# A change to a kernel

A Trainium2 kernel in Tile. Each change is traced through the code before it is run; then its result is given, and at the end why.

## The inputs

From the reference program:

~~~python
D_MODEL = 2048
BATCH = 1
SEQ = 256
DEPTH = 1
MLA_HEADS = 16
MLA_Q_RANK = 512
MLA_KV_RANK = 256
MLA_NOPE_DIM = 128
MLA_ROPE_DIM = 64
MLA_V_DIM = 128
ROPE_THETA = 10000.0
SWA_Q_HEADS = 32
SWA_KV_HEADS = 4
SWA_HEAD_DIM = 64
SWA_GROUP = SWA_Q_HEADS // SWA_KV_HEADS
WINDOW = 128
BLOCK = 128
REL_BUCKETS = 32
REL_MAX_DIST = 128
D_FF = 5632
CONV_WIDTH = 3
N_BRANCHES = 2
EPS = 1e-6
MLA_WIDTH = MLA_HEADS * MLA_V_DIM
SWA_WIDTH = SWA_Q_HEADS * SWA_HEAD_DIM
SWA_KV_WIDTH = SWA_KV_HEADS * SWA_HEAD_DIM
IN_SPLITS = (MLA_Q_RANK, MLA_KV_RANK, MLA_ROPE_DIM, SWA_WIDTH, SWA_KV_WIDTH, SWA_KV_WIDTH, N_BRANCHES * D_MODEL)
IN_COLS = MLA_Q_RANK + MLA_KV_RANK + MLA_ROPE_DIM + SWA_WIDTH + 2 * SWA_KV_WIDTH + N_BRANCHES * D_MODEL
kernel_name = "hybrid_mla_swa_gated_convffn"
_drawn_inputs = setup_inputs
def setup_inputs(seed: int = 0) -> dict:
    key = jax.random.key(seed)
    ks = jax.random.split(key, 24)
    L = DEPTH
    f32 = jnp.float32
    def w(k, shape, fan_in):
        return jax.random.normal(k, shape, f32) * fan_in ** -0.5
    def gain(k, shape):
        return 1.0 + 0.05 * jax.random.normal(k, shape, f32)
    return {
        "x": jax.random.normal(ks[0], (BATCH, SEQ, D_MODEL), f32),
        "norm_mix_pre": gain(ks[1], (L, D_MODEL)),
        "norm_mix_post": gain(ks[2], (L, D_MODEL)),
        "norm_ffn_pre": gain(ks[3], (L, D_MODEL)),
        "norm_ffn_post": gain(ks[4], (L, D_MODEL)),
        "w_in": w(ks[5], (L, D_MODEL, IN_COLS), D_MODEL),
        "mla_q_norm": gain(ks[6], (L, MLA_Q_RANK)),
        "mla_w_q_up": w(ks[7], (L, MLA_Q_RANK, MLA_HEADS * (MLA_NOPE_DIM + MLA_ROPE_DIM)), MLA_Q_RANK),
        "mla_kv_norm": gain(ks[8], (L, MLA_KV_RANK)),
        "mla_w_kv_up": w(ks[9], (L, MLA_KV_RANK, MLA_HEADS * (MLA_NOPE_DIM + MLA_V_DIM)), MLA_KV_RANK),
        "swa_sinks": jax.random.normal(ks[10], (L, SWA_Q_HEADS), f32),
        "rel_bias_table": 0.5 * jax.random.normal(ks[11], (REL_BUCKETS, SWA_Q_HEADS), f32),
        "w_o_mla": w(ks[12], (L, MLA_WIDTH, D_MODEL), MLA_WIDTH),
        "w_o_swa": w(ks[13], (L, SWA_WIDTH, D_MODEL), SWA_WIDTH),
        "w_out": w(ks[14], (L, D_MODEL, D_MODEL), D_MODEL),
        "ffn_w_up": w(ks[15], (L, D_MODEL, 2 * D_FF), D_MODEL),
        "ffn_conv_w": w(ks[16], (L, CONV_WIDTH, D_FF), CONV_WIDTH),
        "ffn_conv_b": 0.01 * jax.random.normal(ks[17], (L, D_FF), f32),
        "ffn_w_down": w(ks[18], (L, D_FF, D_MODEL), D_FF),
    }
def setup_inputs(seed=0):
    import zlib
    import numpy as np
    out = dict(_drawn_inputs(seed))
    spreads = {}
    factors = {'ffn_conv_b': 8.0}
    for name, (base, spread) in spreads.items():
        noise = np.random.default_rng([zlib.crc32(name.encode()), seed]).standard_normal(out[name].shape)
        drawn = base * np.exp(spread * noise) if base else spread * noise
        out[name] = __import__('jax').numpy.asarray(drawn.astype(out[name].dtype))
    for name, factor in factors.items():
        out[name] = (out[name] * factor).astype(out[name].dtype)
    return out
~~~

## The kernel

This version passes the check below. Parts that the changes do not touch are left out, as marked.

~~~python
import math
from collections import defaultdict
from contextlib import ExitStack
import numpy as np
import concourse.bass as bass
import concourse.tile as tile
from concourse import mybir
from concourse.masks import make_identity
F32 = mybir.dt.float32
F32R = mybir.dt.float32r
BF16 = mybir.dt.bfloat16
I32 = mybir.dt.int32
# ... lines 13 to 15 left out
P = 128
D = 2048
S = 256
NT = 2
KT = D // P
# ... lines 21 to 35 left out
def trunk_layer(ctx, tc, x, g_mix_post, g_ffn_post, w_in, w_q, w_kv, sinks, wo_a, wo_b, w_out, w_up, w_down,
                head_cols, conv_cols, bands, rope_tab, out):
    nc = tc.nc
    vec, act, pe, pool = nc.vector, nc.scalar, nc.tensor, nc.gpsimd
    def open_pool(name, bufs=1, **kw):
# ... lines 41 to 43 left out
    pacc = ctx.enter_context(tc.tile_pool(name="pacc", bufs=4, space=PS))
# ... lines 45 to 47 left out
    base = ctx.enter_context(tc.tile_pool(name="base", bufs=1))
    ring = ctx.enter_context(tc.tile_pool(name="ring", bufs=RING))
    def sb(pl, shape, name, dt=F32, tag=None, bufs=None):
        return pl.tile(shape, dt, name=name, tag=tag or name, **({"bufs": bufs} if bufs else {}))
# ... lines 52 to 91 left out
            raw = ring.tile([P, 1024], F32, name=f"raw{i}", tag="raw", bufs=RAW)
# ... lines 93 to 112 left out
        for _, f in sorted(steps.pop(now[0], ()), key=lambda e: e[0]):
# ... lines 114 to 120 left out
        return [pacc.tile([P, 512], F32, name=f"acc{tag}_{i}_{t}", tag="acc") for t in range(NT)]
# ... lines 122 to 125 left out
    def gemm(xh, xl, w, k0, nk, c0, n, split=None, extra=None, apart=None, rest=None):
        kc = 1024 // n if n in (256, 512) else 2
        acc = new_acc("g")
        todo = []
        cuts = list(range(0, nk, kc)) + [nk]
        for ci, (k, ke) in enumerate(zip(cuts[:-1], cuts[1:])):
# ... lines 132 to 134 left out
            for j in range(kk):
                kt = k + j
                wh, wl = hi[:, j * n:(j + 1) * n], lo[:, j * n:(j + 1) * n]
                for t in range(NT):
                    def go(kt=kt, t=t, wh=wh, wl=wl):
                        xs = [x_(k0 + kt)[:, t * P:(t + 1) * P] for x_ in (xh, xl)]
                        if apart is not None and t == 1 and kt >= apart:
                            mm3(acc[t][:, 0:256], *xs, wh[:, 0:256], wl[:, 0:256], False, kt == nk - 1)
                            rest.append(lambda: mm3(rest[0][:, 0:256], *xs, wh[:, 256:512], wl[:, 256:512], kt == apart, kt == nk - 1))
                        else:
                            mm3(acc[t][:, :n], *xs, wh, wl, kt == 0, kt == nk - 1)
                    if split is not None and t == 1 and ci >= split:
                        todo.append(go)
# ... lines 148 to 150 left out
        return acc, todo
    def gemm_t(xs, w, nk, c0, acc):
        for k in range(0, nk, 4):
# ... lines 154 to 156 left out
            def high():
                for n, (hi, _) in enumerate(ws):
# ... lines 159 to 164 left out
            def low():
                for n, (_, lo) in enumerate(ws):
# ... lines 167 to 185 left out
        vec.tensor_tensor(y, y, t, op=ALU.mult)
        vyy()
        vec.tensor_scalar(u, t, 0.375, -1.25, op0=ALU.mult, op1=ALU.add)
        vec.tensor_tensor(u, u, t, op=ALU.mult)
        vec.scalar_tensor_tensor(y, u, 1.875, y, op0=ALU.add, op1=ALU.mult)
        return y
    def split_to(hi, lo, src, scale=None):
        if scale is None:
            act.copy(hi, src)
            vec.tensor_tensor(lo, src, hi.bitcast(F32), op=ALU.subtract)
        else:
            act.activation(hi, src, AF.Copy, scale=scale)
            vec.scalar_tensor_tensor(lo, src, scale, hi.bitcast(F32), op0=ALU.mult, op1=ALU.subtract)
# ... lines 199 to 218 left out
    def head():
        kv = [pss.tile([P, 512], F32, name=f"acckv{t}", tag="s") for t in range(NT)]
        qa = [pacc.tile([P, 512], F32, name=f"accq{t}", tag="acc") for t in range(NT)]
# ... lines 222 to 224 left out
        order = lambda k: (slice(512, 1024), slice(0, 512)) if k < 3 else (slice(0, 1024),)
# ... lines 226 to 242 left out
        def conv(k):
            raw, hi, lo = ws[k]
            parts = order(k)
            if k == 0:
                parts = (slice(512, 768), slice(768, 1024), slice(0, 512))
# ... lines 248 to 260 left out
        def square(p):
            if p == 0:
                act.activation(xcol[0][:, 0:256], gx[:, 40:296], AF.Square)
                act.activation(xcol[0][:, 256:512], xcol[0][:, 256:512], AF.Square)
                return
            to = xcol[p if p < 6 else p - 5]
            act.activation(to, xcol[p], AF.Square)
            vec.tensor_tensor(xcol[0], xcol[0], to, op=ALU.add)
            if p == 7:
                vec.tensor_tensor(xcol[0][:, 0:256], xcol[0][:, 0:256], xcol[0][:, 256:512], op=ALU.add)
        def norm():
# ... lines 272 to 274 left out
            vec.tensor_scalar(v1, ps[:, 0:NT], 1.0 / D, EPS, op0=ALU.mult, op1=ALU.add)
# ... lines 276 to 278 left out
        def products(k):
# ... lines 280 to 282 left out
            def mm(a, x_, w_, t, c=None, start=False, stop=False):
                c = c or slice(0, 512)
                pe.matmul(o(a)[t][:, c], xs[x_][t], w_[:, 512 * a + c.start:512 * a + c.stop], start=start, stop=stop)
            if k == 0:
                for x_ in range(2):
                    for c in (slice(0, 256), slice(256, 512)):
# ... lines 289 to 292 left out
                for c in (slice(0, 256), slice(256, 512)):
# ... lines 294 to 303 left out
            else:
                for a in (1, 0):
                    for t in range(NT):
                        for n, (x_, w_) in enumerate(((0, hi), (0, lo), (1, hi))):
# ... lines 308 to 319 left out
        for k in range(1, KT):
# ... lines 321 to 329 left out
            if 5 <= k < 13:
                square(k - 5)
# ... lines 332 to 346 left out
    def kv_evac(acc):
        for t in range(NT):
            kk = sb(lpool, [P, 4, 2, 64], f"kd{t}", tag="stg0", bufs=2)
            a3 = acc[t].rearrange("p (a b) -> p a b", b=64)
            act.activation(kk[:, :, 0, :], a3[:, 0:4, :], AF.Copy, scale=r1[:, t:t + 1])
# ... lines 352 to 379 left out
        pt = pacc.tile([P, 512], F32R, name=f"xp{u}", tag="acc")
# ... lines 381 to 387 left out
    def p_transpose(p, dst, tag):
        pt = pst.tile([P, 512], F32, name=f"pt{tag}", tag="t")
        for j, c in enumerate((2, 0, 1)):
            pe.transpose(pt[:, j * P:(j + 1) * P], p[:, c * P:(c + 1) * P], ident)
        split_to(dst[0], dst[1], pt[:, 0:384])
    def swa_unit(u, t0):
# ... lines 394 to 402 left out
        def score(i):
# ... lines 404 to 410 left out
            vec.tensor_tensor_reduce(p[:, P:384], sp[:, 256:512], bias[:, P:384], op0=ALU.add, op1=ALU.min, scale=-1.0, scalar=-NEG, accum_out=mx[:, i, 1:2])
            vec.tensor_tensor_reduce(p[:, 0:P], p[:, 0:P], sp[:, 0:P], op0=ALU.add, op1=ALU.min, scale=-1.0, scalar=-NEG, accum_out=mx[:, i, 0:1])
# ... lines 413 to 422 left out
        def expo(i):
            pb = st["p"]
            for t, (a, b) in enumerate(((0, 128), (128, 384))):
                act.activation(pb[:, i, a:b], pb[:, i, a:b], AF.Exp, bias=st["mx"][:, i, t:t + 1], scale=-1.0,
                               accum_out=st["sm"][:, i, t:t + 1])
        def norm():
# ... lines 429 to 431 left out
            for i in range(2):
                for t, (a, b) in enumerate(((0, 128), (128, 384))):
                    if i:
                        act.activation(pb[:, i, a:b], pb[:, i, a:b], AF.Copy, scale=sm[:, i, t:t + 1])
# ... lines 436 to 441 left out
        def pv():
# ... lines 443 to 453 left out
            for j in range(2):
                c = slice(j * 256, (j + 1) * 256)
# ... lines 456 to 478 left out
    def gate_b(j):
        acc, _ = gemm(XH, XL, w_in, 0, KT, C_GB + 512 * j, 512)
        tb = []
        for t in range(NT):
            g = stg(f"tb{j}_{t}", j)
            act.activation(g, acc[t], AF.Tanh, scale=rh[:, t:t + 1])
# ... lines 485 to 491 left out
    def latent(acc, n, goff, hi_t, lo_t, name, into=None):
        lat, ss = [], sb(base, [P, NT], f"{name}_ss")
        for t in range(NT):
            l = into[t] if into else stg(f"{name}{t}", 1)
            act.activation(l[:, :n], acc[t][:, :n], AF.Copy, scale=r1[:, t:t + 1])
            act.activation(acc[t][:, :n], l[:, :n], AF.Square, accum_out=ss[:, t:t + 1])
# ... lines 498 to 503 left out
        def tr(p):
# ... lines 505 to 508 left out
            for j in range(2):
                c = slice(j * 256, (j + 1) * 256)
# ... lines 511 to 516 left out
        vec.tensor_tensor(dst, src, b(c, 64), op=ALU.mult)
        vec.tensor_tensor(tmp[:, :, 0:32], src[:, :, 32:64], b(s[:, 0:32], 32), op=ALU.mult)
        vec.tensor_tensor(tmp[:, :, 32:64], src[:, :, 0:32], b(s[:, 32:64], 32), op=ALU.mult)
        vec.tensor_tensor(dst, dst, tmp, op=ALU.add)
    acc, _ = gemm(XH, XL, w_in, 0, KT, 0, 512)
# ... lines 522 to 525 left out
    acc, _ = gemm(XH, XL, w_in, 0, KT, C_KV, KVR + ROPE)
    krd = [stg(f"kr{t}", 1) for t in range(NT)]
    for t in range(NT):
        v3 = krd[t][:, 256:512].rearrange("p (a b) -> p a b", b=64)
        act.activation(v3[:, 0, :], acc[t][:, KVR:KVR + ROPE], AF.Copy, scale=r1[:, t:t + 1])
# ... lines 531 to 544 left out
        acc, _ = gemm(OH, OL, wo_b, 0, KT, 512 * j, 512)
# ... lines 546 to 577 left out
        pt = pacc.tile([P, 512], F32R, name=f"qrT{u}", tag="acc")
# ... lines 579 to 584 left out
    def heads2(of, name, u, w, cols, nk, ch, cl, scale):
# ... lines 586 to 595 left out
        of[u] = sb(p2, [P, 2, 512], f"{name}{u}", F32R, tag=name, bufs=2)
        split_to(of[u][:, 0, :], of[u][:, 1, :], ps, scale)
# ... lines 598 to 603 left out
    def v_proj(r):
        hi, lo = wchunk(wkv5[:, :, 4 * r:4 * r + 4, 1, :], [2, 4, 128])
        v_of[r] = [sb(p2, [P, NT, 512], f"v{part}{r}", F32R, tag="mv" + part, bufs=2) for part in "hl"]
        for t in range(NT):
            ps = pss.tile([P, 512], F32, name=f"v{r}_{t}", tag="s")
            for k in range(2):
                c = slice(k * 512, (k + 1) * 512)
                mm3(ps, CKH(k)[:, t * P:(t + 1) * P], CKL(k)[:, t * P:(t + 1) * P], hi[:, c], lo[:, c], k == 0, k == 1)
            split_to(v_of[r][0][:, t, :], v_of[r][1][:, t, :], ps)
    def mla_unit(u, t0):
        st = {}
        def score(i):
# ... lines 616 to 620 left out
            cs = slice(i * 256, (i + 1) * 256)
            q, k, xr = qn_of[u], kn_of[u], xr_of[u]
            o, qs = sp[:, 0:256], slice(i * 256 + P, (i + 1) * 256)
            for n, (w, v_) in enumerate(((q[:, 0, qs], k[:, 0, cs]), (q[:, 0, qs], k[:, 1, cs]), (q[:, 1, qs], k[:, 0, cs]),
                                         (xr[:, qs], krx[:, 0, :]), (xr[:, qs], krx[:, 1, :]))):
                pe.matmul(o, w, v_, start=n == 0, stop=n == 4)
            o, qs = sp[:, 256:512].rearrange("p (a b) -> p a b", a=2), slice(i * 256, i * 256 + P)
            kk = k[:, :, i * 256:i * 256 + P]
            for n, (w, v_) in enumerate(((q[:, 0, qs], kk), (q[:, 1, qs], kk), (xr[:, qs], krx[:, :, 0:P]))):
# ... lines 630 to 632 left out
            vec.tensor_tensor_reduce(p1_, sp[:, 0:256], mask2, op0=ALU.add, op1=ALU.min, scale=-1.0, scalar=-NEG, accum_out=mx[:, i, 1:2])
            vec.tensor_tensor(p0, sp[:, 256:384], causal, op=ALU.add)
            vec.tensor_tensor_reduce(p0, p0, sp[:, 384:512], op0=ALU.add, op1=ALU.min, scale=-1.0, scalar=-NEG, accum_out=mx[:, i, 0:1])
            act.activation(p1_, p1_, AF.Exp, bias=mx[:, i, 1:2], scale=-1.0, accum_out=sm[:, i, 1:2])
            act.activation(p0, p0, AF.Exp, bias=mx[:, i, 0:1], scale=-1.0, accum_out=sm[:, i, 0:1])
        def norm():
            pb, sm = st["p"], st["sm"]
            vec.reciprocal(sm, sm)
            for i in range(2):
                for t, (a, b) in enumerate(((0, 128), (128, 384))):
# ... lines 643 to 648 left out
        def pv(i):
            po = pacc.tile([P, 512], F32, name=f"mpo{u}_{i}", tag="acc")
# ... lines 651 to 660 left out
            s_ = slice(i * 256, (i + 1) * 256)
# ... lines 662 to 682 left out
    for j in range(4):
        acc, _ = gemm(XH, XL, w_in, 0, KT, C_GA + 512 * j, 512)
        for t in range(NT):
            g = stg(f"ta{j}_{t}", j)
            act.activation(g, acc[t], AF.Tanh, scale=rh[:, t:t + 1])
# ... lines 688 to 695 left out
    MH_, ML_ = pair_view(mth), pair_view(mtl)
    sb(p3, [P, 16], "pad_c")
    es6, p6 = open_pool("p6")
# ... lines 699 to 718 left out
    gpost = sb(p6, [P, D], "gpost", tag="gp")
    def load_gpost(j):
        c = slice(j * 512, (j + 1) * 512)
# ... lines 722 to 730 left out
        acc, _ = gemm(AH, AL, wo_a, 0, KT, 512 * j, 512)
# ... lines 732 to 737 left out
    yg = [[sb(p6, [P, 512], f"yg_{t}_{j}", tag="f" + "ab"[t], bufs=4) for j in range(4)] for t in range(NT)]
    W_BLOCKS = [(512 * j, 512) for j in range(4)]
    ssy = [sb(p3, [P, 4], f"ssy{t}") for t in range(NT)]
    jk = lambda name: sb(p6, [P, 512], name, tag="jk", bufs=1)
    def y_evac(acc, b, t):
        c0, n = W_BLOCKS[b]
        j, o = c0 // 512, c0 % 512
        act.activation(jk(f"yj{b}_{t}")[:, :n], acc[t][:, :n], AF.Square, accum_out=ssy[t][:, b:b + 1])
# ... lines 746 to 749 left out
    HH, HL = (lambda k: HS(k)[:, 0:256]), (lambda k: HS(k)[:, 256:512])
    ssh = [sb(p3, [P, 4], f"ssh{t}") for t in range(NT)]
    rf = [None, None]
    def resid(t):
        with tc.high_priority(200):
            v = sb(p3, [P, 1], f"vy{t}")
            vec.tensor_reduce(v, ssy[t], axis=AX.X, op=ALU.add)
            vec.tensor_scalar(v, v, 1.0 / D, EPS, op0=ALU.mult, op1=ALU.add)
            r = rsqrt(v, 1, f"ry{t}", p3)
        for j in range(4):
# ... lines 760 to 764 left out
            ts = slice(t * P, (t + 1) * P)
            for i in range(4):
                k = 4 * j + i
                act.activation(HH(k)[:, ts], pt[:, i * P:(i + 1) * P], AF.Copy, scale=gmat[:, 16 + k:17 + k])
# ... lines 769 to 772 left out
    def x2_norm(t):
        for j in range(4):
            act.activation(jk(f"xj{t}_{j}"), x2[t][j], AF.Square, accum_out=ssh[t][:, j:j + 1])
        v = sb(p3, [P, 1], f"vh{t}")
        vec.tensor_reduce(v, ssh[t], axis=AX.X, op=ALU.add)
        vec.tensor_scalar(v, v, 1.0 / D, EPS, op0=ALU.mult, op1=ALU.add)
        r = rsqrt(v, 1, f"rf{t}", p3)
        rf[t] = r
    def x2_rows():
        pr = pst.tile([P, 512], F32, name="rfT", tag="t")
        for t in range(NT):
            rb = sb(p6, [P, P], f"rfb{t}", tag="uu", bufs=3)
            vec.tensor_copy(rb, rf[t][:, 0:1].to_broadcast([P, P]))
            pe.transpose(pr[:, t * P:(t + 1) * P], rb, ident)
        row = sb(p3, [P, 256], "rfrow")
        act.copy(row, pr[:, 0:256])
        return row
    for b in range(4):
        c0, n = W_BLOCKS[b]
        last = b == 3
        acc, todo = gemm(MH_, ML_, w_out, 0, KT, c0, n, split=0 if last else None, extra={i: (px,) for i in range(EXTRA)} if last else None)
        if b == 0:
            es4.close()
            es8, p8 = open_pool("p8")
        if last:
            y_evac(acc, b, 0)
            resid(0)
            for f in todo:
                f()
            y_evac(acc, b, 1)
        else:
            for t in range(NT):
                y_evac(acc, b, t)
    first_extra = {0: (p8,)} | {i + 1: (px,) for i in range(EXTRA)}
    first_extra[EXTRA + 2] = (None, p8)
    resid(1)
    gT, dsum = [[], []], []
    GH, GL = pair_view(gT[0]), pair_view(gT[1])
    def conv_sum(a, cc, k):
        w0, w1, w2, cb_ = (cvT[:, 44 * q + k:44 * q + k + 1] for q in range(4))
        act.activation(cc, a, AF.Identity, scale=w2, bias=cb_)
        vec.scalar_tensor_tensor(cc[:, 1:256], a[:, 0:255], w1, cc[:, 1:256], op0=ALU.mult, op1=ALU.add)
        vec.scalar_tensor_tensor(cc[:, 2:256], a[:, 0:254], w0, cc[:, 2:256], op0=ALU.mult, op1=ALU.add)
    def conv_gelu(st, k):
        cc, g = st[k % 4], st["g"][k % 4]
        uu = sb(p6, [P, 256], f"uu{k}", tag="uu", bufs=3)
        act.activation(uu, cc, AF.Square, scale=math.sqrt(0.044715))
        vec.scalar_tensor_tensor(uu, uu, 1.0, cc, op0=ALU.add, op1=ALU.mult)
        act.activation(uu, uu, AF.Tanh, scale=GELU_C)
        vec.scalar_tensor_tensor(g, uu, 1.0, cc, op0=ALU.add, op1=ALU.mult)
        vec.tensor_tensor(g, g, rfrow[0], op=ALU.mult)
    def pair(name):
        a = sb(p6, [P, 512], name, tag="fa", bufs=4)
        return a[:, 0:256], a[:, 256:512]
    def join(a, acc):
        act.copy(a, acc[:, 256:512])
        vec.tensor_tensor(a, a, acc[:, 0:256], op=ALU.add)
    def conv_first(sa, k, st):
        pt = pacc.tile([P, 512], F32, name=f"fT{k}", tag="acc")
        for t in range(NT):
            pe.transpose(pt[:, t * P:(t + 1) * P], sa[t][:, (k % 4) * P:(k % 4 + 1) * P], ident)
        _, st[k % 4] = pair(f"ca{k}")
        conv_sum(pt[:, 0:256], st[k % 4], k)
    def conv_next(acc, k, st):
        a, st[k % 4] = pair(f"ca{k}")
        join(a, acc)
        vec.tensor_tensor(a, a, rfrow[0], op=ALU.mult)
        conv_sum(a, st[k % 4], k)
    def conv_b(acc, k, st, slot):
        b, _ = pair(f"cb{k}")
        g = st["g"][k % 4]
        join(b, acc)
        vec.scalar_tensor_tensor(g, g, 0.5, b, op0=ALU.mult, op1=ALU.mult)
        i = slot // 2
        if i not in seven[k // 24]:
            split_to(GH(slot), GL(slot), g)
        elif slot % 2:
            gs = st["gs"][k % 4 // 2]
            a11, a21, a12, a22 = (gs[:, c * P:c * P + P] for c in range(4))
            sf = sb(p6, [P, 512], f"sf{k}", tag="fa", bufs=4)
            s1, s2, s4 = (sf[:, c * P:c * P + P] for c in range(3))
            vec.tensor_tensor(s1, a21, a22, op=ALU.subtract)
            vec.tensor_tensor(a21, a11, a21, op=ALU.subtract)
            vec.tensor_tensor(s2, a11, s1, op=ALU.subtract)
            vec.tensor_tensor(s4, a12, s2, op=ALU.subtract)
# ... lines 858 to 864 stand in the diff
        gs = [sb(p6, [P, 512], f"gg{c}_{i}", tag="fb", bufs=4) for i in range(2)]
        st = {"gs": gs, "g": [gs[i // 2][:, (i % 2) * 256:(i % 2) * 256 + 256] for i in range(4)]}
        if first:
            acc, todo = gemm(HH, HL, w_up, 0, KT, 512 * c, 512, split=0, extra=first_extra)
            for f in todo:
                f()
            x2_norm(0)
            x2_norm(1)
            sa = []
            for t in range(NT):
                a = sb(p6, [P, 512], f"fa{t}", tag="fa", bufs=4)
                act.activation(a, acc[t], AF.Copy, scale=rf[t][:, 0:1])
                sa.append(a)
            rfrow.append(x2_rows())
            drain()
            es8.close()
            esx.close()
            es7, p7 = open_pool("p7")
            for q, part in enumerate("hl"):
                gT[q][:] = [slot_a(i, part) if i < 8 else sb(p7, [P, 512], f"g{part}{i}", F32R) for i in range(12)]
            sums[:] = [[sb(p7, [P, 384], f"sum{part}{i}", F32R) for part in "hl"] for i in range(4)]
            pair7[:] = [sb(p7, [P, 1024], f"pair7{i}") for i in "ab"]
            dsum[:] = [[sb(p7, [P, 512], f"ds{t}_{j}") for j in range(4)] for t in range(NT)]
            for i in range(4):
                at(now[0] + 1 + i, lambda i=i: conv_first(sa, 4 * c + i, st))
        else:
            acc = [pacc.tile([P, 512], F32, name=f"acca{c}_{i}", tag="acc") for i in range(4)]
            gemm_t(HS, w_up, KT, 512 * c, acc)
            for i in range(4):
                at(now[0] + i, lambda i=i: conv_next(acc[i], 4 * c + i, st))
        for i in range(4):
            at(now[0] + (5, 7, 8, 9)[i], lambda i=i: conv_gelu(st, 4 * c + i))
        acb = [(pss, pst)[i // 2].tile([P, 512], F32, name=f"accb{c}_{i}", tag="st"[i // 2]) for i in range(4)]
        gemm_t(HS, w_up, KT, DFF + 512 * c, acb)
        for i in range(4):
            at(now[0] + (0, 1, 2, 4)[i], lambda i=i: conv_b(acb[i], 4 * c + i, st, slot0 + i))
        return es7 if first else None
    es7 = ffn_up(0, 0, first=True)
    raw7 = sb(p6, [P, D], "raw7", tag="gp")
    for c in range(1, 6):
        ffn_up(c, 4 * c)
    def down7(half, k0, orders, ended, apart=None, rest=None):
        n7 = seven[half]
        todo = [[], []]
        jobs = []
        def block(J, order, last):
            st = {"acc": None, "prod": {}}
            begun = set()
            src = lambda k: w_down[(k0 + k) * P:(k0 + k + 1) * P, 1024 * J:1024 * J + 1024]
            cut = lambda w, c: [w_[:, c * 512:c * 512 + 512] for w_ in w]
            def mm(o, a, b, stop, cols=slice(0, 512)):
                if st["acc"] is None:
                    st["acc"] = [pacc.tile([P, 512], F32, name=f"accd{half}{J}_{i}", tag="acc") for i in range(4)]
                start = o not in begun
                begun.add(o)
                into = st["acc"][o] if isinstance(o, int) else rest[0] if o == "rest" else st["prod"][o]
                mm3(into[:, 0:cols.stop - cols.start], *a, *(w_[:, cols] for w_ in b), start, stop)
            def plain(ks, end):
                ws = {}
                def conv():
                    for k in ks:
                        ws[k] = wchunk(src(k), [1024])
                def run():
                    for o in range(4):
                        for k in ks:
                            t, c = divmod(o, 2)
                            def go(k=k, o=o, t=t, c=c):
                                xs = [x_(k)[:, t * P:t * P + P] for x_ in (GH, GL)]
                                stop = end and k % 2 == 1
                                w = cut(ws[k], c)
                                if last and apart is not None and o == 3 and k >= apart + 1:
                                    mm(3, xs, w, stop, slice(0, 256))
                                    rest.append(lambda: mm("rest", xs, w, stop, slice(256, 512)))
                                else:
                                    mm(o, xs, w, stop)
                            if last and apart is not None and t and k >= apart:
                                todo[c].append(go)
                            else:
                                go()
                    for _ in ks:
                        tick()
                    if end:
                        ended(J, st["acc"])
                jobs.append((len(ks), conv, run))
            def products(i, stop):
                w, tag = {}, f"{half}{J}{i}"
                e, o = raw7[:, 0:1024], raw7[:, 1024:2048]
                b11, b12, b21, b22 = e[:, 0:512], e[:, 512:1024], o[:, 0:512], o[:, 512:1024]
                parts = lambda n: [ring.tile([P, 1024], F32R, name=f"w{part}{n}{tag}", tag="w" + part) for part in ("hi", "lo")]
                (t1, t3), (t2, t4) = ([p_[:, c * 512:c * 512 + 512] for c in range(2)] for p_ in pair7)
                def conv_rows():
                    nc.sync.dma_start(e, src(2 * i))
                    nc.sync.dma_start(o, src(2 * i + 1))
                    w["e"] = [sb(p6, [P, 512], f"we{part}{tag}", F32R, tag="fa", bufs=4) for part in "hl"]
                    split_to(*w["e"], b11)
                    w["o"] = parts("o")
                    split_to(*w["o"], o)
                    b12x2 = b12.unsqueeze(1).to_broadcast([P, 2, 512])
                    r4 = raw7.rearrange("p (a b) -> p a b", a=4)
                    vec.tensor_tensor(pair7[0].rearrange("p (a b) -> p a b", a=2), r4[:, 0:4:3, :], b12x2, op=ALU.add)
                    vec.tensor_tensor(t2, t1, b22, op=ALU.add)
                def conv_sums():
                    w["x"] = parts("x")
                    act.copy(w["x"][0], pair7[0])
                    vec.tensor_tensor(t4, t2, b21, op=ALU.add)
                    vec.tensor_tensor(w["x"][1], pair7[0], w["x"][0].bitcast(F32), op=ALU.subtract)
                    w["y"] = parts("y")
                    split_to(*w["y"], pair7[1])
                a11, s3, a12, a22 = ([g[i][:, c * P:c * P + P] for g in gT] for c in range(4))
                s1, s2, s4 = ([g[:, c * P:c * P + P] for g in sums[i]] for c in range(3))
                def run_rows():
                    if not st["prod"]:
                        for n, (pl, tg) in {"p1": (pss, "s"), "p6": (pss, "s"), "p7": (pst, "t"), "q5": (pst, "t")}.items():
                            st["prod"][n] = pl.tile([P, 512], F32, name=f"{n}d{half}{J}", tag=tg)
                    mm("p1", a11, w["e"], stop)
                    mm(0, a12, cut(w["o"], 0), False)
                    mm(1, s4, cut(w["o"], 1), False)
                    tick()
                def run_sums():
                    mm("q5", s1, cut(w["x"], 0), stop)
                    mm("p7", s3, cut(w["x"], 1), stop)
                    mm("p6", s2, cut(w["y"], 0), stop)
                    mm(2, a22, cut(w["y"], 1), False)
                    if stop:
                        joined()
                    tick()
                jobs.append((1, conv_rows, run_rows))
                jobs.append((2, conv_sums, run_sums))
            def joined():
                d = [dsum[o // 2][2 * J + o % 2] for o in range(4)]
                prod = st["prod"]
                n = now[0]
                tt = lambda *a_, op: (lambda: vec.tensor_tensor(*a_, op=op))
                if half == 0:
                    act.copy(d[0], prod["p1"])
                    for i, f in enumerate((tt(d[1], prod["p6"], d[0], op=ALU.subtract), tt(d[2], d[1], prod["p7"], op=ALU.subtract),
                                           tt(d[1], d[1], prod["q5"], op=ALU.add), tt(d[3], d[2], prod["q5"], op=ALU.add))):
                        at(n + 1 + i // 2, f)
                    return
                e = [sb(p6, [P, 512], f"e{i}_{J}", tag="fb", bufs=4) for i in range(3)]
                act.copy(e[0], prod["p1"])
                for i, f in enumerate((tt(e[1], prod["p6"], e[0], op=ALU.subtract), tt(e[2], e[1], prod["p7"], op=ALU.subtract),
                                       tt(d[1], d[1], prod["q5"], op=ALU.add), tt(d[3], d[3], prod["q5"], op=ALU.add),
                                       tt(d[1], d[1], e[1], op=ALU.add), tt(d[2], d[2], e[2], op=ALU.subtract),
                                       tt(d[3], d[3], e[2], op=ALU.add), tt(d[0], d[0], e[0], op=ALU.add))):
                    at(n + 1 + i // 2, f)
            end7 = [i for i in order if i in n7][-1]
            for i in order:
                if i in n7:
                    products(i, i == end7)
                elif i == order[-1] and not (last and apart is not None):
                    plain((2 * i, 2 * i + 1), True)
                else:
                    plain((2 * i,), False)
                    plain((2 * i + 1,), i == order[-1])
        for J, order in orders:
            block(J, order, J == orders[-1][0])
        out_, held = 0, 0
        for n, _, run in jobs:
            while out_ < len(jobs) and held + jobs[out_][0] <= RING:
                held += jobs[out_][0]
                jobs[out_][1]()
                out_ += 1
            run()
            held -= n
        return todo
# ... lines 1031 to 1036 stand in the diff
    by_hand = {mybir.EngineType.DVE, mybir.EngineType.Activation, mybir.EngineType.PE}
    done = []
    with tc.manual_schedule(engines=by_hand):
        down7(0, 0, ((0, [4, 5, 6, 7, 0, 8, 1, 9, 2, 10, 3, 11]), (1, [4, 0, 5, 6, 1, 7, 2, 8, 3, 9, 10, 11])),
              lambda J, acc: done.append(acc) if J else kept(J, acc))
    kept(1, done[0])
    for c in range(6, 11):
        ffn_up(c, 4 * (c - 6))
    gpost2 = [sb(base, [P, 512], f"bh{j}") for j in range(4)]
    x2[:] = [[sb(base, [P, 512], f"bl{4 * t + j}") for j in range(4)] for t in range(NT)]
    for j in range(4):
        at(now[0] + 6 + j, lambda j=j: pin(nc.sync.dma_start(gpost2[j], g_ffn_post[512 * j:512 * j + 512].partition_broadcast(P))))
        for t in range(NT):
            at(now[0] + 22 + 2 * j + t, lambda t=t, j=j: pin(nc.sync.dma_start(x2[t][j], x2_d[t, j])))
    ssz = [sb(p3, [P, 5], f"ssz{t}") for t in range(NT)]
    before = [sb(p3, [P, 1], f"before{t}") for t in range(NT)]
    def z_evac(acc, b, t, copied=False):
        z = sb(p6, [P, 512], f"z{b}_{t}", tag="fb", bufs=4)
        if copied:
            act.copy(z, acc)
        def total():
            vec.tensor_tensor(z, dsum[t][b], z if copied else acc, op=ALU.add)
        def scaled():
            jt = sb(p6, [P, 512], f"zj{b}_{t}", tag="jk", bufs=1)
            act.activation(jt, z, AF.Square, scale=D ** -0.5, accum_out=ssz[t][:, b:b + 1])
            vec.scalar_tensor_tensor(dsum[t][b], z, -0.5, gpost2[b], op0=ALU.mult, op1=ALU.mult)
        if copied:
            at(now[0] + b + t, total)
            at(now[0] + 1 + b + t, scaled)
        else:
            total()
            scaled()
# ... lines 1069 to 1086 stand in the diff
        act.activation(u, mean, AF.Sqrt, bias=part)
        vec.tensor_tensor(v, mean, part, op=ALU.add)
# ... lines 1089 to 1098 stand in the diff
            return
        for o in range(4):
            z_evac(acc[o], o % 2, o // 2, copied=True)
        at(now[0] + 8, lambda: pin(act.activation(first, ssz[0][:, 0:1], AF.Sqrt)))
# ... lines 1103 to 1125 stand in the diff
RING = 5
WARM = 28
EXTRA = 3
RAW = 3
def _rope_table():
    inv = np.float32(10000.0) ** (-np.arange(0, ROPE, 2, dtype=np.float32) / np.float32(ROPE))
    ang = np.arange(S, dtype=np.float32)[:, None] * inv[None, :].astype(np.float32)
    c, s = np.cos(ang).astype(np.float32), np.sin(ang).astype(np.float32)
    full = np.stack([np.concatenate([c, c], 1), np.concatenate([-s, s], 1)], 1)
    return np.concatenate([full * np.float32(SC_MLA), full], 1).astype(np.float32)
def _bands(table):
    rows = np.full((SH, 384), NEG, np.float32)
    for n in range(128):
        if n < 16:
            b = n
        else:
            b = min(31, 16 + int(np.float32(np.log(np.float32(n) / np.float32(16))) / np.float32(math.log(8)) * np.float32(16)))
        rows[:, 128 + n] = table[b]
    q, k = np.arange(P)[:, None], np.arange(P)[None, :]
    own, prev = 128 + q - k, 256 + q - k
    full = rows[:, np.concatenate([own, prev, own], 1)]
    return np.ascontiguousarray(full.reshape(SH // 2, 2, P, 384).transpose(0, 2, 1, 3))
def _columns(*rows):
    return np.ascontiguousarray(np.concatenate([np.asarray(r).reshape(-1, P).T for r in rows], 1))
_INS = ["x", "norm_mix_post", "norm_ffn_post", "w_in", "mla_w_q_up", "mla_w_kv_up", "swa_sinks", "w_o_mla", "w_o_swa",
        "w_out", "ffn_w_up", "ffn_w_down"]
def kernel(**inputs):
    import concourse.bacc as _bacc
    from concourse.bass_utils import run_bass_kernel_spmd as _run
    nc = _bacc.Bacc("TRN2", target_bir_lowering=False, num_devices=1)
    arrays, args = {}, []
    given = {k: np.asarray(v) for k, v in inputs.items()}
    laid = {
        "head_cols": np.ascontiguousarray(np.concatenate([
            _columns(given["norm_mix_pre"], given["norm_ffn_pre"], given["mla_q_norm"], given["mla_kv_norm"]),
            np.zeros((P, 2), np.float32),
            given["x"][0].T.reshape(KT, P, S).transpose(1, 0, 2).reshape(P, KT * S)], 1)),
        "conv_cols": _columns(given["ffn_conv_w"], given["ffn_conv_b"]),
        "bands": _bands(given["rel_bias_table"]),
        "rope_tab": _rope_table(),
    }
    for name in _INS + list(laid):
        a = np.ascontiguousarray(laid[name] if name in laid else given[name])
        arrays[f"in_{name}_dram"] = a
        ap = nc.dram_tensor(f"in_{name}_dram", a.shape, mybir.dt.from_np(a.dtype), kind="ExternalInput").ap()
        args.append(ap if name in laid else ap[0])
    o = nc.dram_tensor("out_0_dram", (1, S, D), F32, kind="ExternalOutput").ap()
    with tile.TileContext(nc) as tc:
        with ExitStack() as ctx:
            trunk_layer(ctx, tc, *args, o[0])
    r = _run(nc, [arrays], core_ids=[0])
    return r.results[0]["out_0_dram"]
~~~

## The check

Each version is built for the chip and then run in the instruction-level simulator with its race detector on. The run must end, and the outputs must be finite and agree with the reference within bounds. A version can fail by a data race, a semaphore race, a deadlock, NaN or inf, wrong values, a read of memory that it has not written, or a refusal by the build. The simulator fills memory that was never written with NaN and refuses most reads of bytes that still belong to an earlier tile. Tile gives a tile its slot at its first write; tiles of one tag take their slots in the order in which the code first writes them, while other ready work may be reordered; a deadlock over slots is found when the kernel is built.

## Change 1, to the kernel above

~~~diff
--- before.py
+++ after.py
@@ -858,7 +858,7 @@
             split_to(gT[0][i], gT[1][i], gs)
             split_to(*sums[i], sf[:, 0:384])
     rfrow = []
-    seven = [range(4), range(2)]
+    seven = [range(4), range(3)]
     sums = []
     pair7 = []
     def ffn_up(c, slot0, first=False):
@@ -1031,6 +1031,9 @@
     def kept(J, acc):
         for o in range(4):
             d = dsum[o // 2][2 * J + o % 2]
+            if J and o % 2:
+                vec.tensor_tensor(d, acc[o], d, op=ALU.add)
+                continue
             c = sb(p6, [P, 512], f"c{J}_{o}", tag="fb", bufs=4)
             act.copy(c, acc[o])
             at(now[0] + o // 2, lambda d=d, c=c, o=o: vec.tensor_tensor(d, c, d, op=ALU.subtract if o == 2 else ALU.add))
@@ -1069,18 +1072,6 @@
     def blocks_before(t):
         vec.tensor_reduce(before[t], ssz[t][:, 0:3], axis=AX.X, op=ALU.add)
         vec.tensor_scalar(before[t], before[t], EPS, None, op0=ALU.add)
-    def z_evac_apart(acc, rest):
-        z = sb(p6, [P, 512], "z3_1", tag="fb", bufs=4)
-        jt = sb(p6, [P, 512], "zj3_1", tag="jk", bufs=1)
-        vec.tensor_tensor(z, dsum[1][3], acc, op=ALU.add)
-        for h, mean in enumerate((ssz[1][:, 3:4], ssz[1][:, 4:5])):
-            c = slice(256 * h, 256 * h + 256)
-            if h:
-                vec.tensor_tensor(z[:, c], z[:, c], rest[:, 0:256], op=ALU.add)
-            act.activation(jt[:, c], z[:, c], AF.Square, scale=D ** -0.5, accum_out=mean)
-            vec.scalar_tensor_tensor(dsum[1][3][:, c], z[:, c], -0.5, gpost2[3][:, c], op0=ALU.mult, op1=ALU.mult)
-            if h == 0:
-                vec.tensor_tensor(before[1], before[1], mean, op=ALU.add)
     def finish(t, mean):
         part = before[t][:, 0:1]
         v, r, u = (sb(p3, [P, 1], f"rz{n}{t}") for n in "vyu")
@@ -1089,10 +1080,12 @@
         vec.reciprocal(r, u)
         vec.scalar_tensor_tensor(u, v, r[:, 0:1], r, op0=ALU.mult, op1=ALU.mult)
         vec.scalar_tensor_tensor(r, u, -3.0, r, op0=ALU.add, op1=ALU.mult)
-        for n, (j, a, b) in enumerate(((0, 0, 256), (1, 0, 512), (2, 0, 512), (3, 0, 512), (0, 256, 512))):
+        def piece(n):
+            j, a, b = ((0, 0, 256), (1, 0, 512), (2, 0, 512), (3, 0, 512), (0, 256, 512))[n]
             d = dsum[t][j][:, a:b]
             vec.scalar_tensor_tensor(d, d, r[:, 0:1], x2[t][j][:, a:b], op0=ALU.mult, op1=ALU.add)
             (nc.scalar if t and n % 2 else nc.sync).dma_start(out[t * P:(t + 1) * P, j * 512 + a:j * 512 + b], d)
+        return piece
     def half_done(J, acc):
         if J:
             done.append(acc)
@@ -1103,23 +1096,52 @@
     done.clear()
     rest = [None]
     with tc.manual_schedule(engines=by_hand):
-        todo = down7(1, 24, ((0, [2, 3, 4, 5, 0, 6, 1, 7, 8, 9]), (1, [2, 0, 3, 4, 1, 5, 6, 7, 8, 9])), half_done, 15, rest)
+        todo = down7(1, 24, ((0, [3, 4, 5, 6, 0, 7, 1, 8, 2, 9]), (1, [3, 0, 4, 1, 5, 2, 6, 7, 8, 9])), half_done, 15, rest)
         rest[0] = pss.tile([P, 512], F32, name="accrest", tag="s")
         acc = done[0]
-        z_evac(acc[0], 2, 0)
+        def total(o):
+            z = sb(p6, [P, 512], f"z{o}_last", tag="fb", bufs=4)
+            vec.tensor_tensor(z, dsum[o // 2][2 + o % 2], acc[o], op=ALU.add)
+            return z
+        def square(z, o, c=slice(0, 512), mean=None):
+            jt = sb(p6, [P, 512], f"zj{o}_{c.start}", tag="jk", bufs=1)
+            mean = ssz[o // 2][:, 2 + o % 2:3 + o % 2] if mean is None else mean
+            act.activation(jt[:, c], z[:, c], AF.Square, scale=D ** -0.5, accum_out=mean)
+        def scaled(z, o, c=slice(0, 512)):
+            j = 2 + o % 2
+            vec.scalar_tensor_tensor(dsum[o // 2][j][:, c], z[:, c], -0.5, gpost2[j][:, c], op0=ALU.mult, op1=ALU.mult)
+        z0 = total(0)
+        square(z0, 0)
+        z1 = total(1)
+        square(z1, 1)
+        scaled(z0, 0)
         blocks_before(0)
-        z_evac(acc[1], 3, 0)
-        finish(0, ssz[0][:, 3:4])
+        scaled(z1, 1)
+        piece = finish(0, ssz[0][:, 3:4])
+        for n in range(3):
+            piece(n)
         for f in todo[0]:
             f()
-        z_evac(acc[2], 2, 1)
-        blocks_before(1)
+        z2 = total(2)
+        square(z2, 2)
         for f in todo[1]:
             f()
         for f in rest[1:]:
             f()
-        z_evac_apart(acc[3], rest[0])
-    finish(1, ssz[1][:, 4:5])
+        piece(3)
+        z3 = total(3)
+        first_half, second = slice(0, 256), slice(256, 512)
+        square(z3, 3, first_half)
+        blocks_before(1)
+        scaled(z2, 2)
+        vec.tensor_tensor(z3[:, second], z3[:, second], rest[0][:, 0:256], op=ALU.add)
+        square(z3, 3, second, ssz[1][:, 4:5])
+        vec.tensor_tensor(before[1], before[1], ssz[1][:, 3:4], op=ALU.add)
+        piece(4)
+        scaled(z3, 3)
+        piece = finish(1, ssz[1][:, 4:5])
+        for n in range(5):
+            piece(n)
     es7.close()
     es6.close()
     es3.close()
~~~

### Trace

1. The hunks, in order.
- `seven`: the second half gets three seven-product groups (0, 1, 2) where it had two. This touches `gT`, `sums`, the ring tiles, and the `e`/`dsum` joins.
- `kept`: for J = 1 and odd o, one VectorE add reads `acc[o]` directly, with no "fb" copy.
- `z_evac_apart` is removed.
- `finish` returns `piece(n)` instead of looping.
- The `orders` of the second `down7` change, and the tail is split into `total`, `square`, `scaled` and `piece` (tags "fb" and "jk", columns of `ssz` and `before`).

2. Do the operands of group 2 exist? In `conv_b`, c = 7 gives k = 28, 29 with slots 4, 5, so i = 2 and `k // 24` is 1. At slot 5 the branch uses `st["gs"][0]` and writes `gT[0][2]`, `gT[1][2]` and `sums[2]`. `sums` has four entries, and `products(2, …)` reads those same names. The write comes first and the shapes are unchanged.

3. `kept(1, done[0])`: o = 1 and o = 3 add `acc[o]` into `d`. The sign agrees, since only o = 2 subtracts. There is one PSUM tensor input and one SBUF input, which VectorE may take. The half-0 joins for J = 1 end at step n+2, and groups 9, 10 and 11 follow group 3, so `d` is finished before it is read.

4. Group coverage: `[3,4,5,6,0,7,1,8,2,9]` and `[3,0,4,1,5,2,6,7,8,9]` each name 0 to 9 once. `end7` is 2 in both, so `stop` falls on group 2.
 - Deferred chunks in the last block are k = 15 to 19: five chunks against RING = 5. No later ring tile is made, so none waits for their slots.

5. When do the joins of block J = 0 in half 1 run? Let `now[0]` be n when `run_sums` of group 2 calls `joined()`. Eight functions go to `at(n + 1 + i // 2, f)`:
 - n+1: e1, e2.
 - n+2: `d[1]` and `d[3]` plus q5.
 - n+3: `d[1] += e[1]`, `d[2] -= e[2]`.
 - n+4: `d[3] += e[2]`, `d[0] += e[0]`.

 After group 2 only group 9 remains. It is `order[-1]` and the block is not last, so it is the single job `plain((18, 19), True)`. `run_sums` ticks once, that job ticks twice, and then `ended` runs with `now[0]` = n+3, if each tick advances by one. The body of `tick` is mostly left out. If it pops before it advances, steps to n+2 have run; if it advances first, steps to n+3 have run. In both cases the n+4 pair is pending when `half_done(0, acc)` is called. Formerly group 1 was followed by groups 7, 8 and 9, whose ticks exhausted all eight.

6. Does that matter for values? `z_evac(acc[0], 0, 0, copied=True)` places `total` at `now[0] + 0` = n+3, which reads `dsum[0][0]`. The addition `d[0] += e[0]`, on the same tile, is at n+4. So z for this block lacks the whole P1 sum, the `a11*b11` products of three groups. `scaled` at n+4 then works from that z. That is a wrong value if the kernel gets as far as running.

7. Does the slot order hold? The tag "fb" has `bufs=4`. `e0`, `e1` and `e2` were first written in `joined` and hold three slots. `half_done` then makes four more "fb" tiles, each first written at once by `act.copy(z, acc)`.
 - The first, z0_0, can take the fourth slot.
 - The next ones need a slot of an `e` tile.
 - Pending readers at that point: e0 by `d[0] += e[0]` (n+4), e2 by `d[3] += e[2]` (n+4), and e1 by `d[1] += e[1]` (n+3, possibly already issued).

 At best one `e` slot is free, so the second or third z copy waits for an instruction written later in the code. Neither z0_0's own `total` nor its `scaled` has been issued either.

8. Can that later instruction go ahead on VectorE? The block runs under `tc.manual_schedule(engines=by_hand)`, with DVE, Activation and PE in the set. Taking this as code order on each of these engines, what lies between the z copies and the n+4 functions is counted from `held`.
 - Before `run_rows` of group 2: rows 1 + sums 2 + plain(18,19) 2 = 5.
 - After it: 4, and plain(6) is converted, giving 5.
 - After `run_sums`: 3, and plain(7) and rows of group 0 are converted, giving 5.
 - After plain(18,19): 3, and `conv_sums` of group 0 (2) is converted, giving 5.

 So after the z copies come `act.copy(w["x"][0], pair7[0])` on ScalarE and `vec.tensor_tensor(w["x"][1], pair7[0], w["x"][0].bitcast(F32), …)` on VectorE. The n+4 pair comes only in a tick of the following runs.

9. The cycle:
 - The blocked z copy on ScalarE waits for an `e` slot.
 - That slot's last reader is `d[0] += e[0]` or `d[3] += e[2]` on VectorE.
 - These stand behind the subtraction for `w["x"][1]` on VectorE.
 - The subtraction needs the copy to `w["x"][0]`, which stands behind the blocked z copy in ScalarE's order. The Trainium skill's PSUM page describes the ScalarE and VectorE queues as strict FIFO, so nothing overtakes on the chip either.

 The cycle closes under both readings of `tick`.

10. Could the same happen for J = 1? Group 2 is followed there by groups 6 to 9, eight one-tick jobs, so all eight join steps run before `done.append`. No cycle there, and `accrest` follows the last reads of p1 and p6.

11. The tail: `square(z0, 0)` writes `ssz[0][:, 2:3]` before `blocks_before(0)` reads 0:3. `square(z2, 2)` likewise precedes `blocks_before(1)`. `z3`'s first half is squared into column 3 before its addition to `before[1]`, and the second half into column 4 before `finish(1, …)`. The `rest[0]` add has one PSUM input. `piece(0)` to `piece(4)` cover all five ranges for both t, and the second `piece` is rebound only after `piece(4)` of t = 0. All of this is orderly.

12. Weighing: two faults come from placing group 2 just before group 9 in block 0. The slot cycle over "fb" is met first, when the build allocates slots. The missing P1 in `dsum[0][0]` would show as wrong values only if the kernel got as far as running. The forecast is a deadlock over slots at the build, with wrong values as the alternative.

Verdict before the run: it deadlocks (chance of passing: 4 in 100).

### Result

The version deadlocked.

~~~text
DeadlockException: Deadlock detected!
Tile raw447_13692 (needed by I-13693, InstDMACopy from kernel.py::102) is waiting for a slot of tag 'raw' of pool 'ring' (bufs=3); all of that tag's slots are held by raw444_13571, raw445_13596, raw446_13673.
Tile z1_0_13537 (needed by I-13538, InstTensorCopy from kernel.py::1059) is waiting for a slot of tag 'fb' of pool 'p6' (bufs=4); all of that tag's slots are held by e0_0_13485, e1_0_13486, e2_0_13487, z0_0_13535.
Tile accd11_1_13553 (needed by I-13559, InstMatmult from kernel.py::123) is waiting for a slot of tag 'acc' of pool 'pacc' (bufs=4); all of that tag's slots are held by accd10_1_13108, accd10_2_13109, accd10_3_13110, accd11_0_13552.
If the tiles on a line above must be live at the same time, raise bufs= for their tag or give some of them another tag.
  line 1195, in kernel: with tile.TileContext(nc) as tc:
~~~

## Trying a fix

Steps 5 and 7 to 9 found this. `z1_0` waits for `fb`, held by `e0_0`, `e1_0`, `e2_0` and `z0_0`; the last reads of `e0_0` and `e2_0` stand at n+4, behind `half_done(0, acc)`. The `raw` and `acc` lines are likely followers. Group 2 needs more ticks after it.

~~~diff
--- before.py
+++ after.py
@@ -1097,5 +1097,5 @@
     rest = [None]
     with tc.manual_schedule(engines=by_hand):
-        todo = down7(1, 24, ((0, [3, 4, 5, 6, 0, 7, 1, 8, 2, 9]), (1, [3, 0, 4, 1, 5, 2, 6, 7, 8, 9])), half_done, 15, rest)
+        todo = down7(1, 24, ((0, [3, 4, 5, 6, 0, 7, 1, 2, 8, 9]), (1, [3, 0, 4, 1, 5, 2, 6, 7, 8, 9])), half_done, 15, rest)
         rest[0] = pss.tile([P, 512], F32, name="accrest", tag="s")
         acc = done[0]
~~~

With groups 8 and 9 after group 2, the ticks reach n+5, so the n+4 additions precede the z copies under either reading of `tick`, and `dsum[0][0]` is complete before `total`. The new risk is groups 1 and 2 side by side: their four `we` tiles fill tag `fa` exactly, the held count stays at 5, and `raw7` and `pair7` are reused in engine order. A fault in the rewritten tail could still show, though step 11 found it orderly. Chance of passing: 82 in 100.

The patched version passed the check.

The run confirms that group 2 one group earlier removes the deadlock and gives values within bounds; it was not run on a chip. The patch cures the fault by placing the joins before the z copies, and keeps all of the change except the plain group between groups 1 and 2 in block J = 0. The forecast's "the held count stays at 5" is false: it only never exceeds 5. After the second `plain` job of group 7 it is 4. Nor is `raw7` reused by engine order alone: `nc.sync.dma_start` refills it, and each refill has to wait for its readers on ScalarE and VectorE.

## Why change 1 failed

The rule is that a tile keeps its slot until its last access, here a read. A manual schedule, taken as code order on each engine in its set, lets no later instruction of that engine in the block overtake a blocked write; here the readers on VectorE stand behind a subtraction that needs a copy behind the blocked one on ScalarE. The message gives the waiting tile and the four holders; the rest of the cycle is read from the code. Before the change, group 1 ended the products and groups 7, 8 and 9 followed, enough ticks for every join. The order of sums into `dsum` needs ticks after the last product group as well: an addend must be joined before `total` reads the tile.

On a chip. The build stops while the instructions are being ordered, so no program exists and nothing reaches a chip.

The trace in hindsight. Steps 5 and 7 to 9 decided it, with the right cause. Step 7 is false in "`e0`, `e1` and `e2` were first written in `joined`": `joined` itself writes only e0, by `act.copy(e[0], prod["p1"])`; e1 and e2 are written in the n+1 step, as step 5 itself listed. The slots held stay three. Step 9 is too narrow in naming only `d[0] += e[0]` or `d[3] += e[2]` as the slot's last reader: if `tick` pops first, the soonest slot to be freed is that of e1, whose last reader is `d[1] += e[1]` of n+3; that add also stands behind the subtraction, so the cycle still closes. Steps 5 to 7 left open how `tick` advances; the message names the second z copy while e1 is still held, which fits popping first. The second fault, `total` for `dsum[0][0]` at n+3 ahead of `d[0] += e[0]` at n+4, was not run; the patched version lacks it, since all eight joins come before its `half_done`.

To carry over. When a reordered block moves work that queues delayed steps, count the ticks left before the next code that takes slots of the same tag or reads the same sums. Under a manual schedule, a pending last reader placed after the new allocation can close a cycle.
